# A change to a kernel

A Trainium2 kernel in Tile. Each change is traced through the code before it is run; then its result is given, and at the end why.

## The inputs

From the reference program:

~~~python
D_MODEL = 1024
BATCH = 1
SEQ = 512
DEPTH = 1
ROPE_THETA = 500000.0
NORM_EPS = 1e-6
MLA_HEADS = 8
MLA_NOPE = 64
MLA_ROPE = 32
MLA_V = 64
KV_LORA = 4 * MLA_V
Q_LORA = 3 * KV_LORA
ATTN_Q_BLOCK = 128
MOBA_HEADS = 8
MOBA_HD = 64
MOBA_ROT = MOBA_HD // 4
MOBA_BLOCK = 256
MOBA_TOPK = 3
MOBA_Q_CHUNK = 32
N_GROUPS = 4
EXPERTS_PER_GROUP = 8
N_EXPERTS = N_GROUPS * EXPERTS_PER_GROUP
EXPERT_TOPK = 2
EXPERT_FF = 256
EXPERT_BLOCK = 256
IN_SPLITS = (Q_LORA, KV_LORA, MLA_ROPE,
             MOBA_HEADS * MOBA_HD, MOBA_HEADS * MOBA_HD, MOBA_HEADS * MOBA_HD,
             D_MODEL, D_MODEL)
IN_WIDTH = sum(IN_SPLITS)
kernel_name = 'hybrid_mla_moba_hmoe_block'
_drawn_inputs = setup_inputs
def setup_inputs(seed: int = 0) -> dict:
    key = jax.random.key(seed)
    ks = jax.random.split(key, 20)
    f32 = jnp.float32
    L = DEPTH
    def dense(k, shape, fan_in):
        return jax.random.normal(k, shape, f32) * fan_in ** -0.5
    def gain(k, shape):
        return 1.0 + 0.02 * jax.random.normal(k, shape, f32)
    return {
        'x': jax.random.normal(ks[0], (BATCH, SEQ, D_MODEL), f32),
        'attn_norm': gain(ks[1], (L, D_MODEL)),
        'w_in': dense(ks[2], (L, D_MODEL, IN_WIDTH), D_MODEL),
        'q_norm': gain(ks[3], (L, Q_LORA)),
        'w_uq': dense(ks[4], (L, Q_LORA, MLA_HEADS * (MLA_NOPE + MLA_ROPE)), Q_LORA),
        'kv_norm': gain(ks[5], (L, KV_LORA)),
        'w_ukv': dense(ks[6], (L, KV_LORA, MLA_HEADS * (MLA_NOPE + MLA_V)), KV_LORA),
        'w_o_mla': dense(ks[7], (L, MLA_HEADS * MLA_V, D_MODEL), MLA_HEADS * MLA_V),
        'w_o_moba': dense(ks[8], (L, MOBA_HEADS * MOBA_HD, D_MODEL), MOBA_HEADS * MOBA_HD),
        'w_out': dense(ks[9], (L, D_MODEL, D_MODEL), D_MODEL),
        'ffn_norm': gain(ks[10], (L, D_MODEL)),
        'w_router_group': dense(ks[11], (L, D_MODEL, N_GROUPS), D_MODEL),
        'b_router_group': 0.01 * jax.random.normal(ks[12], (L, N_GROUPS), f32),
        'w_router_expert': dense(ks[13], (L, N_GROUPS, D_MODEL, EXPERTS_PER_GROUP), D_MODEL),
        'b_router_expert': 0.01 * jax.random.normal(ks[14], (L, N_GROUPS, EXPERTS_PER_GROUP), f32),
        'w_exp_gate': dense(ks[15], (L, N_EXPERTS, D_MODEL, EXPERT_FF), D_MODEL),
        'w_exp_up': dense(ks[16], (L, N_EXPERTS, D_MODEL, EXPERT_FF), D_MODEL),
        'w_exp_down': dense(ks[17], (L, N_EXPERTS, EXPERT_FF, D_MODEL), EXPERT_FF),
        'final_norm': gain(ks[18], (D_MODEL,)),
    }
def setup_inputs(seed=0):
    import zlib
    import numpy as np
    out = dict(_drawn_inputs(seed))
    spreads = {}
    factors = {'attn_norm': 4.088,
     'q_norm': 5.575,
     'kv_norm': 8.0,
     'b_router_group': 27.408,
     'b_router_expert': 29.28,
     'final_norm': 8.433,
     'ffn_norm': 8.0}
    for name, (base, spread) in spreads.items():
        noise = np.random.default_rng([zlib.crc32(name.encode()), seed]).standard_normal(out[name].shape)
        drawn = base * np.exp(spread * noise) if base else spread * noise
        out[name] = jnp.asarray(drawn.astype(out[name].dtype))
    for name, factor in factors.items():
        out[name] = (out[name] * factor).astype(out[name].dtype)
    return out
~~~

## The kernel

This version passes the check below. Parts that the changes do not touch are left out, as marked.

~~~python
import math
from contextlib import ExitStack
import numpy as np
import concourse.bass as bass
import concourse.tile as tile
from concourse import mybir
from concourse.masks import make_identity
F32 = mybir.dt.float32
F32R = mybir.dt.float32r
BF16 = mybir.dt.bfloat16
F16 = mybir.dt.float16
I32 = mybir.dt.int32
U32 = mybir.dt.uint32
AF = mybir.ActivationFunctionType
ALU = mybir.AluOpType
AX = mybir.AxisListType
PSUM = bass.MemoryType.PSUM
P = 128
T = 512
NT = T // P
D = 1024
KD = D // P
QL, KVL, KR = 768, 256, 32
CC = QL + KVL + KR
H = 8
EPS = 1e-6
NEG = -1e30
NE = 32
NH = 20
class Layer:
    def __init__(self, ctx, tc, io):
        self.ctx, self.tc, self.nc, self.io = ctx, tc, tc.nc, io
    def evac_split(self, hi, lo, ps):
        nc = self.nc
        nc.scalar.copy(hi, ps)
        return nc.vector.tensor_tensor(lo, ps, hi.bitcast(F32), ALU.subtract)
    def rstd(self, ss, n):
        nc = self.nc
        r = self.small.tile([P, 1], F32, name="rstd", tag="rstd", bufs=4)
        nc.gpsimd.tensor_scalar(r, ss, 1.0 / n, EPS, ALU.mult, ALU.add)
        nc.gpsimd.tensor_tensor(r, r, self.mhalf, ALU.pow)
        return r
    def load_raw(self, src, shape):
        raw = self.wp.tile([P, *shape], F32, name="wraw", tag="wraw")
        self.last_raw = self.nc.sync.dma_start(raw, src)
        return raw
    def split(self, raw, gain=None):
        nc = self.nc
        hi = self.wp.tile(list(raw.shape), F32R, name="whi", tag="whi")
        lo = self.wp.tile(list(raw.shape), F32R, name="wlo", tag="wlo")
        if gain is None:
            nc.scalar.copy(hi, raw)
            nc.vector.tensor_tensor(lo, raw, hi.bitcast(F32), ALU.subtract)
        else:
            for k in range(raw.shape[1]):
                g = gain[:, k:k + 1]
                nc.scalar.mul(hi[:, k], raw[:, k], g)
                nc.vector.scalar_tensor_tensor(lo[:, k], raw[:, k], g, hi[:, k].bitcast(F32), ALU.mult, ALU.subtract)
        return hi, lo
    def load_split(self, src, shape, gain=None):
        return self.split(self.load_raw(src, shape), gain)
    def half(self, name, dt=F32, shape=(2048,)):
        return self.big.tile([P] + list(shape), dt, name=name, tag="big")
    def ktiles(self, name, dt=F32, n=2):
        hs = [self.half(name, dt, (4, T)) for _ in range(n)]
        return hs
    def proj(self, w, groups, act_hi, act_lo, ncols, evac, gain):
        nc = self.nc
        ps = [self.acc.tile([P, 512], F32, name="pacc", tag="acc") for _ in range(NT)]
        ktot = sum(groups)
        k0 = 0
        for nk in groups:
            if self.first_w:
                hi, lo = self.first_w.pop(0)
            else:
                hi, lo = self.load_split(w(k0, nk), (nk, ncols), gain[:, k0:k0 + nk])
            for t in range(NT):
# ... lines 78 to 86 left out
    def rope(self, dst, src, cc, ss, nh, half, f):
        nc = self.nc
        r = 2 * half
        t1 = self.rw.tile([P, nh, r], F32, name="rope1", tag="rope1", bufs=1)
        t2 = self.rw.tile([P, nh, r], F32, name="rope2", tag="rope2", bufs=1)
        def mul(o, a, b):
            nc.vector.scalar_tensor_tensor(o, a, f, b.unsqueeze(1).to_broadcast([P, nh, b.shape[1]]),
                                           ALU.mult, ALU.mult)
        mul(t1, src, cc)
        mul(t2[:, :, 0:half], src[:, :, half:r], ss[:, 0:half])
        mul(t2[:, :, half:r], src[:, :, 0:half], ss[:, half:r])
        nc.vector.tensor_tensor(dst, t1, t2, ALU.add)
    def setup(self):
        nc, tc, ctx, io = self.nc, self.tc, self.ctx, self.io
        self.const = ctx.enter_context(tc.tile_pool(name="const", bufs=1, side="left"))
        self.small = ctx.enter_context(tc.tile_pool(name="small", bufs=1, side="left"))
        self.big = ctx.enter_context(tc.tile_pool(name="big", bufs=16, side="left"))
        c = self.const
        self.ident = c.tile([P, P], F32, name="ident")
        make_identity(nc, self.ident)
        self.mhalf = c.tile([P, 1], F32, name="mhalf")
        nc.gpsimd.memset(self.mhalf, -0.5)
    def load_consts(self):
        nc, io, c = self.nc, self.io, self.rw
        self.mask = c.tile([P, T], BF16, name="mask", bufs=1)
        self.after(nc.gpsimd.dma_start(self.mask, io["mask"]), self.started)
        self.rt = c.tile([P, NT, 96], F32, name="ropet", bufs=1)
        self.load_late(self.rt, io["rope"].rearrange("(t p) c -> p t c", p=P))
        self.ccA = [self.rt[:, t, 0:32] for t in range(NT)]
        self.ssA = [self.rt[:, t, 32:64] for t in range(NT)]
        self.ccB = [self.rt[:, t, 64:80] for t in range(NT)]
        self.ssB = [self.rt[:, t, 80:96] for t in range(NT)]
    def normed_T(self):
# ... lines 120 to 127 left out
        warm = self.mp.tile([P, 512], F32, name="ptr", tag="m")
        for i in range(12):
            nc.tensor.transpose(warm[:, 0:P], self.ident, self.ident)
        E = mybir.EngineType
# ... lines 132 to 156 left out
    def norm_factor(self, r, x, junk, n):
        nc = self.nc
        nc.scalar.activation(junk, x, AF.Square, accum_out=r)
        self.norm_power(r, n)
    def norm_power(self, r, n):
        nc = self.nc
        nc.gpsimd.tensor_scalar(r, r, 1.0 / n, EPS, ALU.mult, ALU.add)
        nc.gpsimd.tensor_tensor(r, r, self.mhalf, ALU.pow)
    def transpose_split(self, src, nblk, dst, k0, t):
        nc = self.nc
        g = 0
        while g < nblk:
            n = min(4 - (k0 + g) % 4, nblk - g)
            ps = self.mp.tile([P, 512], F32, name="ptr", tag="m")
# ... lines 171 to 177 left out
    def w_in_view(self, c0, nc_):
        w = self.io["w_in"][0]
        def v(k0, nk):
            return w[k0 * P:(k0 + nk) * P, c0:c0 + nc_].rearrange("(j p) f -> p j f", p=P)
        return v
    def mla_compress(self):
# ... lines 184 to 186 left out
        W = CC // 3
        for ch in range(3):
            c0 = ch * W
            def evac(t, ps, c0=c0):
                n = min(W, D - c0)
                r = self.r[:, 0, t:t + 1]
                nc.scalar.mul(craw[t // 2][:, t % 2, c0:c0 + n], ps[:, :n], r)
                if n < W:
                    self.rope(self.kr[:, t].unsqueeze(1), ps[:, n:W].unsqueeze(1), self.ccA[t], self.ssA[t], 1, 16, r)
            self.proj(self.w_in_view(c0, W), (4, 4) if ch else (2, 2, 4), *self.hT, W, evac, self.gx)
        self.cT = (self.ktiles("cThi", F32R), self.ktiles("cTlo", F32R))
        junk = self.half("junk2", F32, (2, D))
# ... lines 199 to 205 left out
        ps = self.mp.tile([P, 512], F32, name="ptr", tag="m")
# ... lines 207 to 210 left out
    def mla_qkv(self):
# ... lines 212 to 216 left out
        for ch in range(2):
            def evac(t, ps, ch=ch):
                pv = ps.rearrange("p (h c) -> p h c", c=128)
                kc = self.rw.tile([P, 4, 96], F32, name="kc", tag="rw")
                r = self.r[:, 2, t:t + 1]
                nc.vector.tensor_scalar(self.V[0][:, t, ch * 256:(ch + 1) * 256].rearrange("p (h c) -> p h c", c=64),
                                        pv[:, :, 64:128], r, None, ALU.mult)
                nc.scalar.mul(kc[:, :, 0:64], pv[:, :, 0:64], r)
                nc.gpsimd.tensor_copy(kc[:, :, 64:96], self.kr[:, t].unsqueeze(1).to_broadcast([P, 4, 32]))
                self.head_T(kc, self.kT[ch], t)
# ... lines 227 to 229 left out
        for ch in range(2):
            def evac(t, ps, ch=ch):
                pv = ps[:, :384].rearrange("p (h c) -> p h c", c=96)
                qr = self.rw.tile([P, 4, 96], F32, name="qr", tag="rw")
                r = self.r[:, 1, t:t + 1]
                nc.scalar.mul(qr[:, :, 0:64], pv[:, :, 0:64], r)
                self.rope(qr[:, :, 64:96], pv[:, :, 64:96], self.ccA[t], self.ssA[t], 4, 16, r)
                self.head_T(qr, self.qT[ch], t)
            self.proj(lambda k0, nk, ch=ch: wq[k0 * P:(k0 + nk) * P, ch * 384:(ch + 1) * 384]
                      .rearrange("(j p) f -> p j f", p=P), (3, 3), *self.cT, 384, evac, self.gc)
    def head_T(self, src, dst, t):
        nc = self.nc
        ps = self.mp.tile([P, 512], F32, name="ptr", tag="m")
        for h in range(4):
            nc.tensor.transpose(ps[0:96, h * P:(h + 1) * P], src[:, h], self.ident)
        nc.vector.tensor_copy(dst[0:96, :, t * P:(t + 1) * P],
                              ps[0:96].rearrange("p (a b) -> p a b", b=P))
    def moba_qkv(self):
# ... lines 248 to 250 left out
        for which in range(2):
            def evac(t, ps, which=which):
                pv = ps.rearrange("p (h c) -> p h c", c=64)
                qr = self.rw.tile([P, 8, 64], F32, name="qrb", tag="rw")
                r = self.r[:, 0, t:t + 1]
                nc.scalar.mul(qr[:, :, 16:64], pv[:, :, 16:64], r)
                self.rope(qr[:, :, 0:16], pv[:, :, 0:16], self.ccB[t], self.ssB[t], 8, 8, r)
                qf = qr.rearrange("p h c -> p (h c)")
                pt = self.mp.tile([P, 512], F32, name="ptr", tag="m")
                for m in range(4):
                    nc.tensor.transpose(pt[:, m * P:(m + 1) * P], qf[:, m * P:(m + 1) * P], self.ident)
                nc.vector.tensor_copy(self.QB[which][:, :, t * P:(t + 1) * P],
                                      pt.rearrange("p (a b) -> p a b", b=P))
            self.proj(self.w_in_view(CC + which * 512, 512), (4, 4), *self.hT, 512, evac, self.gx)
        def evac_v(t, ps):
            nc.scalar.mul(self.V[1][:, t, :], ps, self.r[:, 0, t:t + 1])
        self.proj(self.w_in_view(CC + 1024, 512), (4, 4), *self.hT, 512, evac_v, self.gx)
    def attention(self, br, pairs):
        nc = self.nc
        self.oT[br] = (self.half("oThi", F32R, (4, T)), self.half("oTlo", F32R, (4, T)))
        scale = (96 if br == 0 else 64) ** -0.5
        both = [self.acc.tile([P, 512], F32, name="pacc", tag="acc") for _ in range(2)] if br == 1 else None
        seen = None
        for m in pairs:
            O = self.op.tile([P, T], F32, name="O", tag="o")
            for i in range(NT):
                n = (i + 1) * P
                qs = slice(i * P, n)
                S = both or [self.mp.tile([P, 512], F32, name="S", tag="m") for _ in range(2)]
                for h in range(2):
                    if br == 0:
                        hh = 2 * m + h
                        q = self.qT[hh // 4][0:96, hh % 4, qs]
                        k = self.kT[hh // 4][0:96, hh % 4, 0:n]
                    else:
                        q = self.QB[0][64 * h:64 * h + 64, m, qs]
                        k = self.QB[1][64 * h:64 * h + 64, m, 0:n]
                    mm = nc.tensor.matmul(S[h][:, :n], q, k, start=True, stop=True)
                    if both and seen and h == 0:
                        self.after(mm, seen)
                PT = []
                for h in range(2):
                    E = self.rw.tile([P, T], F32, name="E", tag="E", bufs=4)
                    mx = self.small.tile([P, 1], F32, name="mx", tag="mx", bufs=8)
                    sm = self.small.tile([P, 1], F32, name="sm", tag="sm", bufs=8)
# ... lines 296 to 301 left out
                    pt = self.mp.tile([P, 512], F32, name="ptr", tag="m")
                    for k in range(i + 1):
                        nc.tensor.transpose(pt[:, k * P:(k + 1) * P], E[:, k * P:(k + 1) * P], self.ident)
                    ptb = self.rw.tile([P, T], F32, name="PT", tag="PT", bufs=3)
                    if h == 0:
                        nc.scalar.copy(ptb[:, :n], pt[:, :n])
                    else:
                        nc.vector.tensor_copy(ptb[:, :n], pt[:, :n])
                    PT.append(ptb)
                for k in range(i + 1):
                    for h in range(2):
                        hh = 2 * m + h
                        nc.tensor.matmul(O[64 * h:64 * h + 64, qs], self.V[br][:, k, hh * 64:(hh + 1) * 64],
                                         PT[h][:, k * P:(k + 1) * P], start=k == 0, stop=k == i)
            self.evac_split(self.oT[br][0][:, m], self.oT[br][1][:, m], O)
    def gate_T(self, c0):
        nc = self.nc
        G = self.ktiles("gate")
        for ch in range(4):
            hi, lo = self.load_split(self.w_in_view(c0 + ch * 256, 256)(0, KD), (KD, 256), self.gx)
            for dd in range(2):
                d = ch * 2 + dd
                ds = slice(dd * P, (dd + 1) * P)
                ps = self.acc.tile([P, 512], F32, name="pacc", tag="acc")
                for k in range(KD):
                    nc.tensor.matmul(ps, hi[:, k, ds], self.hT[0][k // 4][:, k % 4], start=k == 0, stop=False)
                    nc.tensor.matmul(ps, hi[:, k, ds], self.hT[1][k // 4][:, k % 4], start=False, stop=False)
                    nc.tensor.matmul(ps, lo[:, k, ds], self.hT[0][k // 4][:, k % 4], start=False, stop=k == KD - 1)
                nc.vector.tensor_tensor(G[d // 4][:, d % 4], ps, self.Rb, ALU.mult)
        return G
    def mix(self, Ga, Gb):
        nc, io = self.nc, self.io
        HT = T // 2
        self.mT = [[self.half(n, F32R, (KD, HT)) for _ in range(2)] for n in ("mThi", "mTlo")]
        for ch in range(4):
            cs = slice(ch * 256, (ch + 1) * 256)
            Wa = self.load_split(io["w_o_mla"][0][:, cs].rearrange("(j p) f -> p j f", p=P), (4, 256))
            Wb = self.load_split(io["w_o_moba"][0][:, cs].rearrange("(j p) f -> p j f", p=P), (4, 256))
            for dd in range(2):
                d = ch * 2 + dd
                ds = slice(dd * P, (dd + 1) * P)
                gs = []
                for G, W, br in ((Ga, Wa, 0), (Gb, Wb, 1)):
                    g = G[d // 4][:, d % 4]
                    gs.append(g)
                    nc.scalar.activation(g, g, AF.Sigmoid)
                    ps = self.acc.tile([P, 512], F32, name="pacc", tag="acc")
                    for k in range(4):
                        nc.tensor.matmul(ps, W[0][:, k, ds], self.oT[br][0][:, k], start=k == 0, stop=False)
                        nc.tensor.matmul(ps, W[0][:, k, ds], self.oT[br][1][:, k], start=False, stop=False)
                        nc.tensor.matmul(ps, W[1][:, k, ds], self.oT[br][0][:, k], start=False, stop=k == 3)
                    nc.vector.tensor_tensor(g, g, ps, ALU.mult)
                nc.vector.tensor_tensor(gs[0], gs[0], gs[1], ALU.add)
                for h in range(2):
                    m, hi, lo = gs[0][:, h * HT:(h + 1) * HT], self.mT[0][h][:, d], self.mT[1][h][:, d]
                    nc.scalar.copy(hi, m)
                    nc.vector.tensor_tensor(lo, m, hi.bitcast(F32), ALU.subtract)
    def attn_out(self):
        nc, io = self.nc, self.io
        x2 = [self.half("x2", F32, (2, D)) for _ in range(2)]
        self.x2 = [x2[t // 2][:, t % 2] for t in range(NT)]
        for t in range(NT):
            nc.sync.dma_start(self.x2[t], io["x"][0, t * P:(t + 1) * P, :])
        w = io["w_out"][0].rearrange("(j p) f -> p j f", p=P)
        def mm(ps, t, k, hi, lo):
            ah, al = (self.mT[i][t // 2][:, k, (t % 2) * P:(t % 2 + 1) * P] for i in range(2))
            nc.tensor.matmul(ps, ah, hi, start=k == 0, stop=False)
            nc.tensor.matmul(ps, ah, lo, start=False, stop=False)
            nc.tensor.matmul(ps, al, hi, start=False, stop=k == KD - 1)
        def add(t, ps, cs):
            nc.vector.tensor_tensor(self.x2[t][:, cs], self.x2[t][:, cs], ps, ALU.add)
        ps = [self.acc.tile([P, 512], F32, name="pacc", tag="acc") for _ in range(NT)]
        for g in range(2):
            hi, lo = self.load_split(w[:, 4 * g:4 * g + 4, 0:512], (4, 512))
            for t in range(NT):
                for k in range(4):
                    mm(ps[t], t, 4 * g + k, hi[:, k], lo[:, k])
                if g == 1:
                    add(t, ps[t], slice(0, 512))
        self.x2T = self.bl.tile([P, D], F32, name="x2T", tag="t4", bufs=1).rearrange("p (h c) -> p h c", h=2)
        ws = [self.load_split(w[:, :, c:c + 256], (KD, 256)) for c in (512, 768)]
        self.junk = self.bl.tile([P, D], F32, name="junk", tag="xg", bufs=1)
        self.hot = self.bl.tile([P, T], F32, name="hot", tag="S", bufs=1).rearrange("p (t s) -> p t s", s=P)
        units = [(p, t) for p in range(2) for t in range(NT)]
        lg = self.op.tile([P, T], F32, name="O", tag="o")
        self.lg = lg[:, 0:160].rearrange("p (t c) -> p t c", c=40)
        self.ix = lg[:, 160:176]
        E = mybir.EngineType
        with self.tc.manual_schedule(engines={E.PE, E.DVE, E.Activation, E.Pool}):
            R, last = {}, []
            for u in range(len(units) + 2):
                here = u < len(units)
                cur = R.get(u - 1)
                old = R.pop(u - 2, None)
                if here:
                    p, t = units[u]
                    hi, lo = ws[p]
                    ps = self.acc.tile([P, 512], F32, name="pacc", tag="acc")[:, 0:256]
                    for k in range(0, 3):
                        mm(ps, t, k, hi[:, k], lo[:, k])
                if u == len(units):
                    self.rows_T = [self.acc.tile([P, 512], F32, name="pacc", tag="acc") for _ in range(2)]
                    self.take_rows(0, range(4))
                if u == 2:
                    nc.scalar.activation(self.small.tile([P, 1], F32, name="exp"), self.x2[0][:, 0:1], AF.Exp, scale=0.0)
                if cur:
                    cur.squares()
                    cur.transposes()
                if old and old.p:
                    old.exps()
                if here:
                    for k in range(3, 6):
                        mm(ps, t, k, hi[:, k], lo[:, k])
                if u == len(units):
                    self.take_rows(0, range(4, 6))
                if old and old.p:
                    old.ranks()
                if u == len(units):
                    self.take_rows(0, range(6, 8))
                if cur:
                    cur.products()
                if cur and cur.p:
                    cur.choose_group()
                if u == len(units):
                    self.take_rows(1, range(8))
                    self.take_rows(2, range(8))
                if u == len(units) + 1:
                    for t in range(NT - 1):
                        last[t].slots()
                    self.take_rows(3, range(8))
                if here:
                    for k in range(6, KD):
                        mm(ps, t, k, hi[:, k], lo[:, k])
                    add(t, ps, slice(512 + 256 * p, 768 + 256 * p))
                    R[u] = Route(self, p, t)
                if cur and cur.p:
                    cur.choose_experts()
                    last.append(cur)
                if u == len(units):
                    self.rows = self.clean_rows()
                if u == len(units) + 1:
                    self.first_rows()
                if old and old.p:
                    old.places()
                    old.weights()
            self.last_slots = last[-1].slots
            nc.scalar.dma_start(self.Wd.rearrange("(t p) c -> p t c", p=P), self.W)
    def first_rows(self):
        nc = self.nc
        self.xT0 = self.new_xT()
        for g in range(2):
            self.scale_T(self.rows_T[g], self.xT0, g, 2)
        nc.scalar.activation(self.small.tile([P, 1], F32, name="silu"), self.mhalf, AF.Silu)
        self.xf = self.const.tile([P, NE // 2], F32, name="xf")
        self.xi = self.const.tile([P, NE // 2], I32, name="xi")
    def tokens(self):
        nc = self.nc
        self.last_slots()
        nc.vector.tensor_copy(self.xf, self.ix)
        nc.vector.tensor_scalar(self.xi, self.xf, 1024.0, None, ALU.add)
    def take_rows(self, t, blocks):
        for j in blocks:
            self.nc.tensor.matmul(self.rows_T[j // 4][:, j % 4 * P:(j % 4 + 1) * P],
                                  self.x2[t].rearrange("s (p j) -> s j p", j=KD)[:, j], self.hot[:, t],
                                  start=j % 4 == 0 and t == 0, stop=t == NT - 1, skip_group_check=True)
    def take_weights(self):
        nc = self.nc
        ps = self.mp.tile([P, 512], F32, name="ptr", tag="m")[:, 0:NE + 1]
        for t in range(NT):
            nc.tensor.matmul(ps, self.hot[:, t], self.W[:, t], start=t == 0, stop=t == NT - 1)
        return self.slot_weights(0, ps, nc.vector)
    def clean_rows(self):
        rows = self.new_rows()
        for r in rows:
            self.nc.gpsimd.memset(r, 0.0)
        return rows
    def new_rows(self):
        return (self.bl.tile([P, D], F32, name="xg", tag="xg", bufs=1),
                self.bl.tile([P, NE + 1], F32, name="wg", tag="wg", bufs=2))
    def load_late(self, dst, src):
        self.after(self.nc.sync.dma_start(dst, src), self.first_raw)
    def route_setup(self):
        nc, tc, io, c = self.nc, self.tc, self.io, self.const
        self.dram = dp = self.ctx.enter_context(tc.tile_pool(name="dram", bufs=1, space=bass.MemoryType.DRAM))
        self.x2d = dp.tile([T, D], F32, name="x2d")
        self.Wd = dp.tile([T, NE + 1], F32, name="Wd")
        self.wr = c.tile([P, KD, 40], F32, name="wr")
        nc.gpsimd.memset(self.wr, 0.0)
        self.load_late(self.wr[:, :, 0:4], io["w_router_group"][0].rearrange("(j p) g -> p j g", p=P))
        for g in range(4):
            self.load_late(self.wr[:, :, 8 + 8 * g:16 + 8 * g],
                              io["w_router_expert"][0, g].rearrange("(j p) e -> p j e", p=P))
        self.gpj = c.tile([P, KD], F32, name="gpj")
        self.load_late(self.gpj, io["ffn_norm"][0].rearrange("(p j) -> p j", p=P))
        gcol = c.tile([P, KD], F32, name="gcol")
        self.load_late(gcol, io["ffn_norm"][0].rearrange("(j p) -> p j", p=P))
        nc.vector.tensor_scalar(self.gpj, self.gpj, 32.0, None, ALU.mult)
        nc.vector.tensor_scalar(gcol, gcol, 32.0, None, ALU.mult)
        nc.vector.tensor_tensor(self.wr, self.wr, gcol.unsqueeze(2).to_broadcast([P, KD, 40]), ALU.mult)
        self.rb = c.tile([P, 40], F32, name="rb")
        nc.gpsimd.memset(self.rb, -3e38)
        self.load_late(self.rb[:, 0:4], io["b_router_group"][0:1, :].to_broadcast([P, 4]))
        self.load_late(self.rb[:, 8:40], io["b_router_expert"].rearrange("o g e -> o (g e)")
                          .to_broadcast([P, 32]))
        self.rc = c.tile([P, 33 + NT], F32, name="rc")
        self.load_late(self.rc, io["rconst"])
        self.iota32 = self.rc[:, 0:32]
        self.slot = self.rc[:, 32:33]
        self.token = self.rc[:, 33:33 + NT]
        self.tri = c.tile([P, 2, P], F16, name="tri")
        self.after(nc.gpsimd.dma_start(self.tri, io["tri"]), self.started)
        self.tm = c.tile([P, T], F16, name="tm")
        self.after(nc.gpsimd.dma_start(self.tm, io["tm"]), self.started)
        self.M = c.tile([P, NT, NE], F16, name="M")
        self.sq = c.tile([P, 2, NT], F32, name="sq")
        self.W = c.tile([P, NT, NE + 1], F32, name="W")
        self.iotaU = c.tile([P, NE], U32, name="iotaU")
        nc.vector.tensor_copy(self.iotaU, self.iota32)
    def new_w(self):
        i = self.nw % NH
        self.nw += 1
        if i == 0:
            return self.bl.tile([P, 2048], F32, name="w", tag="w", bufs=1)
        pool, tag = {11: (self.wp, "wraw"), 12: (self.wp, "wraw"), 13: (self.wp, "whi"), 14: (self.wp, "wlo"),
                     19: (self.wp, "wlo")}.get(i, (self.big, "big"))
        return pool.tile([P, 2048], F32, name="w", tag=tag)
    def load(self, dst, src):
        d = self.nc.sync.dma_start(dst, src)
        if len(self.loads) >= 2:
            self.after(d, self.loads[-2])
        self.loads.append(d)
    def load_w(self, src, how):
        w = self.new_w()
        self.load(w, src.rearrange(how, p=P))
        return w
    def after(self, inst, earlier):
        self.tc.add_manual_dep(_ins(inst), _ins(earlier).name,
                               mybir.DependencyInfo(mybir.DependencyClass.Sync, mybir.DependencyReason.DATA),
                               reason="loads in flight")
    def load_gu(self, q):
        io = self.io
        ws = [[self.load_w(io[n][0, 2 * q + e], "(p j) f -> p (j f)") for e in range(2)]
              for n in ("w_exp_gate", "w_exp_up")]
        return list(zip(*ws))
    def load_d(self, q):
        if q == NE // 2 - 1:
            ws = [self.new_w() for _ in range(2)]
            for h in range(2):
                hs = slice(h * 512, h * 512 + 512)
                for e in range(2):
                    src = self.io["w_exp_down"][0, 2 * q + e].rearrange("(p j) d -> p j d", p=P)
                    self.load(ws[e].rearrange("p (j d) -> p j d", j=2)[:, :, hs], src[:, :, hs])
            return ws
        return [self.load_w(self.io["w_exp_down"][0, 2 * q + e], "(p j) d -> p (j d)") for e in range(2)]
    def row_index(self):
        return self.small.tile([P, 1], I32, name="xi", tag="xi", bufs=4)
    def gather_rows(self, xi, rows=None):
        nc = self.nc
        xg, wg = rows or self.new_rows()
        for dst, src in ((xg, self.x2d), (wg, self.Wd)):
            nc.gpsimd.indirect_dma_start(out=dst, out_offset=None, in_=src,
                                         in_offset=bass.IndirectOffsetOnAxis(ap=xi, axis=0),
                                         bounds_check=T - 1, oob_is_err=False)
        return xg, wg
    def slot_weights(self, q, wg, eng):
        sw = self.small.tile([P, 2], F32, name="sw", tag="sw", bufs=3)
        for e in range(2):
            es = slice(64 * e, 64 * e + 64)
            eng.tensor_copy(sw[es, 0:1], wg[es, 2 * q + e:2 * q + e + 1])
        eng.tensor_copy(sw[:, 1:2], wg[:, NE:NE + 1])
        return sw[:, 0:1], sw[:, 1:2]
    def gathered_T(self, xg, xT, g):
        nc = self.nc
        ps = self.mp.tile([P, 512], F32, name="ptr", tag="m")
        for j in range(4):
            nc.tensor.transpose(ps[:, j * P:(j + 1) * P], xg.rearrange("s (p j) -> s j p", j=KD)[:, g * 4 + j], self.ident)
        self.scale_T(ps, xT, g, 2 * (1 - g))
    def scale_T(self, ps, xT, g, n):
        nc = self.nc
        gains = self.gpj[:, g * 4:g * 4 + 4]
        for j in range(n):
            nc.scalar.mul(xT[:, g * 4 + j], ps[:, j * P:(j + 1) * P], gains[:, j:j + 1])
        nc.vector.tensor_tensor(xT[:, g * 4 + n:g * 4 + 4], ps[:, n * P:].rearrange("p (a b) -> p a b", b=P),
                                gains[:, n:4].unsqueeze(2).to_broadcast([P, 4 - n, P]), ALU.mult)
    def new_xT(self):
        return self.bl.tile([P, D], F32, name="xT", tag="t4", bufs=1).rearrange("p (a b) -> p a b", b=P)
    def gate_up(self, gu, xT, r, between):
        nc = self.nc
        GU = [self.gp.tile([P, T], F32, name=n, tag=n) for n in ("G", "U")]
        a = self.bl.tile([P, 256], F32, name="a", tag="a", bufs=1)
# ... lines 592 to 604 left out
    def act_T(self, a, ps):
        nc = self.nc
        for j in range(2):
            nc.tensor.transpose(ps[:, j * P:(j + 1) * P], a[:, j * P:(j + 1) * P], self.ident)
        aT = a.rearrange("p (a b) -> p a b", b=P)
        nc.scalar.copy(aT, ps.rearrange("p (a b) -> p a b", b=P))
        return aT
    def down(self, wd, aT, sw, half):
        return self.down_split(self.down_products(wd, aT, half), sw, half)
    def down_products(self, wd, aT, half):
        nc = self.nc
        yp = self.yp.tile([P, 512], F32, name="yp", tag="y")
        for j in range(2):
            for e in range(2):
                es = slice(64 * e, 64 * e + 64)
                nc.tensor.matmul(yp[es], aT[:, j, es], wd[e][:, j * D + half * 512:j * D + half * 512 + 512],
                                 start=j == 0, stop=j == 1)
        return yp
    def down_split(self, yp, sw, half):
        nc = self.nc
        yh, yl = (self.yhl[:, (2 * half + i) * 512:(2 * half + i + 1) * 512] for i in range(2))
        nc.scalar.mul(yh, yp, sw)
        nc.vector.scalar_tensor_tensor(yl, yp, sw, yh.bitcast(F32), ALU.mult, ALU.subtract)
        return yh, yl
    def one_hot(self, xf):
        S = self.bl.tile([P, T], F32R, name="S", tag="S", bufs=1)
        self.nc.vector.tensor_scalar(S, self.tm, xf, None, ALU.is_equal)
        return S
    def combine(self, S, y, half, t):
        nc = self.nc
        hs = slice(half * 512, half * 512 + 512)
        cp = self.cp.tile([P, 512], F32, name="cp", tag="c")
        nc.tensor.matmul(cp, S[:, t * P:(t + 1) * P], y[0], start=True, stop=False)
        nc.tensor.matmul(cp, S[:, t * P:(t + 1) * P], y[1], start=False, stop=True)
        nc.vector.tensor_tensor(self.x2[t][:, hs], self.x2[t][:, hs], cp, ALU.add)
    def experts(self):
        nc, tc = self.nc, self.tc
        NP = NE // 2
# ... lines 643 to 645 left out
        self.yhl = self.wp.tile([P, 2048], F32R, name="yhl", tag="whi")
        with tc.manual_schedule(engines={mybir.EngineType.PE, mybir.EngineType.Pool}):
            xT, sw, xg = {0: self.xT0}, {}, {}
            S, y, todo = None, None, []
            for q in range(NP):
                if q > 0 and q + 2 < NP:
                    wgu[q + 2], wd[q + 2] = self.load_gu(q + 2), self.load_d(q + 2)
                    if q + 2 == NP - 1:
# ... lines 654 to 656 left out
                def some(n):
                    for _ in range(min(n, len(todo))):
                        self.combine(S, y[todo[0][0]], *todo[0])
                        todo.pop(0)
                def between(j):
                    if q == 0 and j == 2:
                        self.tokens()
                        xg[1] = self.gather_rows(self.xi[:, 1:2], self.rows)
                    if q == 0 and j == 4:
                        sw[0] = self.take_weights()
                    if q == 0 and j == 9:
                        self.count_blocks()
                    if j % 2 and 3 <= j <= 13:
                        some(1)
                a = self.gate_up(wgu.pop(q), xT.pop(q), lambda: sw[q][1], between)
# ... lines 672 to 680 left out
                S = self.one_hot(self.xf[:, q:q + 1])
# ... lines 682 to 684 left out
                if q == NP - 1:
                    self.last(S, dn, aT, sw[q][0])
                    break
                for h in range(2):
                    y[h] = self.down(dn, aT, sw[q][0], h)
    def last(self, S, dn, aT, sw):
        E = mybir.EngineType
        self.out = [self.big.tile([P, 2, D], F32, name="fin", tag="big") for _ in range(2)]
# ... lines 693 to 706 left out
    def load_final(self):
        nc = self.nc
        self.fin = self.big.tile([P, 2, D], F32, name="fin", tag="big")
        nc.sync.dma_start(self.fin[:, 0], self.io["final_norm"].unsqueeze(0).to_broadcast([P, D]))
    def final_squares(self, t):
        ss = self.small.tile([P, 1], F32, name="ss", tag="ss", bufs=4)
        self.nc.scalar.activation(self.fin[:, 1], self.x2[t], AF.Square, accum_out=ss)
        self.rf[t] = self.rstd(ss, D)
    def final_scale(self, t):
        o = self.out[t // 2][:, t % 2]
        self.nc.vector.scalar_tensor_tensor(o, self.x2[t], self.rf[t], self.fin[:, 0], ALU.mult, ALU.mult)
        self.nc.sync.dma_start(self.io["out"][0, t * P:(t + 1) * P, :], o)
    def count_blocks(self):
        nc, c = self.nc, self.const
        ps = self.mp.tile([P, 512], F32, name="ptr", tag="m")
        for u in range(NT):
            nc.tensor.matmul(ps[0:1, 0:NE], self.tri[:, 1, 0:1], self.M[:, u], start=u == 0, stop=u == NT - 1)
        most, nb, ge = (c.tile([1, n], F32, name=m) for m, n in (("most", 1), ("nb", 1), ("ge", NE)))
        nc.vector.tensor_reduce(most, ps[0:1, 0:NE], AX.X, ALU.max)
        nc.vector.scalar_tensor_tensor(ge, self.iota32[0:1], 64.0, most.to_broadcast([1, NE]), ALU.mult, ALU.is_lt,
                                       accum_out=nb)
        self.nblk = c.tile([1, 1], I32, name="nblk")
        nc.vector.tensor_copy(self.nblk, nb)
    def overflow(self):
        nc, tc, io, c = self.nc, self.tc, self.io, self.const
        n = nc.values_load(self.nblk, min_val=0, max_val=T // 64, skip_runtime_bounds_check_because="at most 512 tokens")
        with tc.If(n > 1):
            ov = [self.half("ov", F32, (2048,)) for _ in range(6)]
            zb = self.half("zb", F16, (T,))
            st = self.half("st", F32, (2,))
            slot, ecol = st[:, 0:1], st[:, 1:2]
            zd = self.dram.tile([NE, T], F16, name="Zd")
            zs = self.half("zs", F16, (T,))[0:NE]
            zp = self.mp.tile([P, 512], F32, name="ptr", tag="m")[0:NE]
            for t in range(NT):
                for u in range(t + 1):
                    nc.tensor.matmul(zp[:, t * P:(t + 1) * P], self.M[:, u], self.tri[:, int(u < t)],
                                     start=u == 0, stop=u == t)
            nc.scalar.copy(zs, zp)
            nc.sync.dma_start(zd, zs)
            nc.gpsimd.tensor_copy(slot, self.slot)
            with tc.For_i(1, n):
                nc.gpsimd.tensor_scalar(slot, slot, 64.0, None, ALU.add)
                for e in range(2):
                    nc.gpsimd.memset(ecol[64 * e:64 * e + 64], float(e))
                with tc.For_i(0, NE, 2) as e0:
                    self.overflow_pair(e0, ov, zb, slot, ecol, zd)
            for t in range(NT):
                self.final_squares(t)
                self.final_scale(t)
    def overflow_pair(self, e0, ov, zb, slot, ecol, zd):
        nc, io = self.nc, self.io
        rows = self.new_rows()
        for r in rows:
            nc.gpsimd.memset(r, 0.0)
        for e in range(2):
            es = slice(64 * e, 64 * e + 64)
            for i, n in enumerate(("w_exp_gate", "w_exp_up", "w_exp_down")):
                nc.sync.dma_start(ov[3 * e + i], io[n][0, bass.ds(e0 + e, 1)].rearrange("o (p j) f -> p (o j f)", p=P))
            nc.sync.dma_start(zb[es], zd[bass.ds(e0 + e, 1)].to_broadcast([64, T]))
        xf = self.small.tile([P, 1], F32, name="xf", tag="xf", bufs=6)
        hit = self.mp.tile([P, 512], F32, name="ptr", tag="m")
        nc.vector.scalar_tensor_tensor(hit, zb, slot, self.tm, ALU.is_equal, ALU.mult, accum_out=xf)
        xi = self.row_index()
        nc.gpsimd.tensor_scalar(xi, xf, 1024.0, None, ALU.add)
        xg, wg = self.gather_rows(xi, rows)
        sw = self.small.tile([P, 1], F32, name="sw", tag="sw", bufs=3)
        nc.vector.scalar_tensor_tensor(hit[:, 0:NE], self.iota32, ecol, wg[:, 0:NE], ALU.is_equal, ALU.mult, accum_out=sw)
        nc.gpsimd.tensor_scalar(ecol, ecol, 2.0, None, ALU.add)
        xT = self.new_xT()
        for g in range(2):
            self.gathered_T(xg, xT, g)
        aT = self.act_T(*self.gate_up([(ov[3 * e], ov[3 * e + 1]) for e in range(2)], xT, lambda: wg[:, NE:NE + 1], lambda j: None))
        S = self.one_hot(xf)
        for h in range(2):
            y = self.down([ov[2], ov[5]], aT, sw, h)
            for t in range(NT):
                self.combine(S, y, h, t)
    def run(self):
        tc, ctx = self.tc, self.ctx
        self.oT = [None, None]
        self.nw, self.loads, self.rf = 0, [], {}
        PS = dict(space=PSUM, reuse_waits="tile")
        SB = dict(reuse_waits="tile")
        self.wp = ctx.enter_context(tc.tile_pool(name="wp", bufs=2, side="right", **SB))
        with ExitStack() as a:
            self.acc = a.enter_context(tc.tile_pool(name="acc", bufs=4, **PS))
            self.mp = a.enter_context(tc.tile_pool(name="mp", bufs=3, **PS))
            self.op = a.enter_context(tc.tile_pool(name="op", bufs=1, **PS))
            with tc.tile_pool(name="rw", bufs=2, side="left", **SB) as self.rw:
                self.normed_T()
                self.load_consts()
                self.mla_compress()
                self.route_setup()
                self.mla_qkv()
                self.attention(0, range(4))
                self.moba_qkv()
                self.attention(1, range(4))
            self.bl = ctx.enter_context(tc.tile_pool(name="bl", bufs=3, side="left", **SB))
            Ga = self.gate_T(CC + 1536)
            Gb = self.gate_T(CC + 2560)
            self.mix(Ga, Gb)
            self.attn_out()
        self.gp = ctx.enter_context(tc.tile_pool(name="gp", bufs=1, **PS))
        self.yp = ctx.enter_context(tc.tile_pool(name="yp", bufs=2, **PS))
        self.cp = ctx.enter_context(tc.tile_pool(name="cp", bufs=2, **PS))
        self.mp = ctx.enter_context(tc.tile_pool(name="mp2", bufs=2, **PS))
        self.experts()
        self.overflow()
def _ins(x):
    return getattr(x, "ins", x)
class Route:
    def __init__(self, L, p, t):
        self.L, self.nc, self.p, self.t = L, L.nc, p, t
        self.x2 = L.x2[t]
        self.cols = ((0, 768), (768, D))[p]
        self.ts = slice(t * P, (t + 1) * P)
    def tmp(self, name, shape, dt=F32):
        return self.L.small.tile([P] + shape, dt, name=name, tag=name, bufs=4 if name == "AB" else 2)
    def squares(self):
        nc, L = self.nc, self.L
        c0, c1 = self.cols
        ss = L.sq[:, self.p, self.t:self.t + 1]
        nc.scalar.activation(L.junk[:, c0:c1], self.x2[:, c0:c1], AF.Square, accum_out=ss)
        nc.scalar.dma_start(L.x2d[self.ts, c0:c1], self.x2[:, c0:c1])
        if self.p == 0:
            nc.gpsimd.tensor_scalar(ss, ss, EPS * D, None, ALU.add)
    def transposes(self):
        nc, L = self.nc, self.L
        self.xT = []
        c0, c1 = self.cols
        for a in range(c0, c1, 512):
            n = min(512, c1 - a)
            ps = L.mp.tile([P, 512], F32, name="ptr", tag="m")
            for j in range(n // P):
                nc.tensor.transpose(ps[:, j * P:(j + 1) * P], self.x2[:, a + j * P:a + (j + 1) * P], L.ident)
            xT = L.x2T[:, (a // 512 + self.p) % 2, 0:n]
            nc.scalar.copy(xT, ps[:, 0:n])
            self.xT += [(a // P + j, xT[:, j * P:(j + 1) * P]) for j in range(n // P)]
    def products(self):
        L = self.L
        self.lg = L.lg[:, self.t]
        for j, xT in self.xT:
            self.nc.tensor.matmul(self.lg, xT, L.wr[:, j], start=j == 0 and self.t == 0, stop=j == KD - 1,
                                  skip_group_check=True)
    def choose_group(self):
        nc, L, t = self.nc, self.L, self.t
        self.W = L.W[:, t]
        self.r = self.W[:, NE:NE + 1]
        nc.gpsimd.tensor_tensor(self.r, L.sq[:, 1, t:t + 1], L.sq[:, 0, t:t + 1], ALU.add)
        nc.gpsimd.tensor_tensor(self.r, self.r, L.mhalf, ALU.pow)
        self.lv = self.tmp("lv", [40])
        nc.vector.scalar_tensor_tensor(self.lv, self.lg, self.r, L.rb, ALU.mult, ALU.add)
        self.g8, gi = self.tmp("g8", [8]), self.tmp("gi", [8], U32)
        nc.vector.max(self.g8, self.lv[:, 0:8])
        nc.vector.max_index(gi, self.g8, self.lv[:, 0:8])
        mk = self.tmp("mk", [4])
        nc.vector.tensor_tensor(mk, L.iotaU[:, 0:4], gi[:, 0:1].to_broadcast([P, 4]), ALU.not_equal)
        self.es = self.tmp("es", [32])
        nc.vector.scalar_tensor_tensor(self.es.rearrange("p (g e) -> p g e", g=4),
                                       mk.unsqueeze(2).to_broadcast([P, 4, 8]), NEG,
                                       self.lv[:, 8:40].rearrange("p (g e) -> p g e", g=4), ALU.mult, ALU.add)
    def choose_experts(self):
        nc, L = self.nc, self.L
        self.v8, vi = self.tmp("v8", [8]), self.tmp("vi", [8], U32)
        nc.vector.max(self.v8, self.es)
        nc.vector.max_index(vi, self.v8, self.es)
        self.Mk = self.tmp("Mk", [2, NE])
        nc.vector.tensor_tensor(self.Mk, L.iotaU.unsqueeze(1).to_broadcast([P, 2, NE]),
                                vi[:, 0:2].unsqueeze(2).to_broadcast([P, 2, NE]), ALU.is_equal)
        nc.vector.tensor_tensor(L.M[:, self.t], self.Mk[:, 0], self.Mk[:, 1], ALU.add)
        self.f = self.tmp("f", [8])
        nc.gpsimd.tensor_scalar(self.f[:, 0:1], self.g8[:, 0:1], -1.0, None, ALU.mult)
        nc.gpsimd.tensor_scalar(self.f[:, 1:2], self.v8[:, 0:1], -1.0, None, ALU.mult)
    def ranks(self):
        nc, L, t = self.nc, self.L, self.t
        N = L.mp.tile([P, 512], F32, name="ptr", tag="m")[:, 0:NE]
        for u in range(t + 1):
            nc.tensor.matmul(N, L.tri[:, int(u < t)], L.M[:, u], start=u == 0, stop=u == t)
        self.at(L.hot[:, t].rearrange("p (e s) -> p e s", e=2), N[:, 0:2])
        self.N = N
    def at(self, out, n):
        slots = self.L.tm[:, 0:64].unsqueeze(1).to_broadcast([P, 2, 64])
        self.nc.vector.scalar_tensor_tensor(out, slots, 2049.0, n.unsqueeze(2).to_broadcast([P, 2, 64]),
                                            ALU.add, ALU.is_equal)
    def places(self):
        nc, L, t, N = self.nc, self.L, self.t, self.N
        n = self.tmp("n", [2])
        for c in range(2):
            nc.vector.scalar_tensor_tensor(self.es, self.Mk[:, c], 1.0, N, ALU.mult, ALU.mult, accum_out=n[:, c:c + 1])
        self.at(self.AB[:, :, 0:64], n)
    def slots(self):
        nc, L, t = self.nc, self.L, self.t
        for e in range(2):
            for c in range(2):
                nc.tensor.matmul(L.ix[64 * e:64 * e + 64], self.AB[:, c, 0:64],
                                 self.AB[:, c, 64:96].rearrange("p (q e) -> p e q", e=2)[:, e],
                                 start=False, stop=t == NT - 1 and c == 1, skip_group_check=True)
    def exps(self):
        nc, f = self.nc, self.f
        self.AB = self.tmp("AB", [2, 96], F16)
        nc.scalar.mul(self.AB[:, :, 64:96], self.Mk, self.L.token[:, self.t:self.t + 1])
        nc.scalar.activation(f[:, 3:4], self.v8[:, 1:2], AF.Exp, bias=f[:, 1:2], scale=1.0)
        nc.scalar.activation(self.tmp("eg", [4]), self.lv[:, 0:4], AF.Exp, bias=f[:, 0:1], scale=1.0,
                             accum_out=f[:, 2:3])
    def weights(self):
        nc, f = self.nc, self.f
        sg, e2, den = (f[:, i:i + 1] for i in range(2, 5))
        w = f[:, 6:8]
        nc.vector.scalar_tensor_tensor(den, e2, 1.0, sg, ALU.add, ALU.mult)
        nc.vector.reciprocal(w[:, 0:1], den)
        nc.vector.tensor_tensor(w[:, 1:2], w[:, 0:1], e2, ALU.mult)
        W = self.W[:, 0:NE]
        nc.vector.tensor_scalar(W, self.Mk[:, 0], w[:, 0:1], None, ALU.mult)
        nc.vector.scalar_tensor_tensor(W, self.Mk[:, 1], w[:, 1:2], W, ALU.mult, ALU.add)
def shape_consts():
    out = {}
    def tab(half):
        e = (-np.arange(half, dtype=np.float32) / np.float32(half)).astype(np.float32)
        inv = np.power(np.float32(500000.0), e).astype(np.float32)
        ang = np.arange(T, dtype=np.float32)[:, None] * inv[None, :]
        c, s = np.cos(ang).astype(np.float32), np.sin(ang).astype(np.float32)
        return [c, c, -s, s]
    out["rope"] = np.ascontiguousarray(np.concatenate(tab(16) + tab(8), axis=1))
    q = np.arange(P)[:, None]
    c = np.arange(T)[None, :]
    out["mask"] = np.where(c <= q + 384, np.float32(0), np.float32(NEG)).astype(np.float32)
    tri = np.ones((P, 2, P), np.float32)
    tri[:, 0] = np.arange(P)[:, None] <= np.arange(P)[None, :]
    tri[:, 0] += 1024.0 * np.eye(P)
    out["tri"] = tri
    rc = np.zeros((P, 33 + NT), np.float32)
    rc[:, 0:32] = np.arange(32)
    rc[:, 32] = 1025 + np.arange(P) % 64
# ... lines 941 to 944 left out
INS = ("x", "attn_norm", "w_in", "q_norm", "w_uq", "kv_norm", "w_ukv", "w_o_mla", "w_o_moba", "w_out",
       "ffn_norm", "w_router_group", "b_router_group", "w_router_expert", "b_router_expert",
       "w_exp_gate", "w_exp_up", "w_exp_down", "final_norm")
def body(tc, io):
    with ExitStack() as ctx:
        L = Layer(ctx, tc, io)
        L.setup()
        L.run()
def kernel(**inputs):
# ... lines 954 to 959 left out
    for n, a in data.items():
        arrays[f"in_{n}_dram"] = a = np.ascontiguousarray(a)
        io[n] = nc.dram_tensor(f"in_{n}_dram", a.shape, mybir.dt.from_np(a.dtype), kind="ExternalInput").ap()
    io["out"] = nc.dram_tensor("out_0_dram", (1, T, D), F32, kind="ExternalOutput").ap()
# ... lines 964 to 968 left out
~~~

## The check

Each version is built for the chip and then run in the instruction-level simulator with its race detector on. The run must end, and the outputs must be finite and agree with the reference within bounds. A version can fail by a data race, a semaphore race, a deadlock, NaN or inf, wrong values, a read of memory that it has not written, or a refusal by the build. The simulator fills memory that was never written with NaN and refuses most reads of bytes that still belong to an earlier tile. Tile gives a tile its slot at its first write; tiles of one tag take their slots in the order in which the code first writes them, while other ready work may be reordered; a deadlock over slots is found when the kernel is built. The race detector takes semaphore waits and drains, with what follows from them, as order. Queue order serves between TensorE's matmuls and transposes, except in the row-tile case below; on another engine it does not order a compute instruction's write after an earlier compute instruction's read, whatever the distance. It also counts as data races, when nothing orders them, two engines on one PSUM bank and 32-partition quadrant, reads included; two matmuls from different row tiles of one tiling mode into one bank and quadrant; and two Pool instructions in which different Q7 cores both read or both write the same 16 partitions, the cores being counted from each operand's start partition. A wait on an engine's compute instruction covers its earlier compute instructions. Most reads of SBUF or PSUM bytes last written under another tensor's name are refused, padding included.

## Change 1, to the kernel above

~~~diff
--- before.py
+++ after.py
@@ -420,7 +420,7 @@
                     self.take_rows(0, range(6, 8))
                 if cur:
                     cur.products()
-                if cur and cur.p:
+                if cur and cur.p and t < NT - 1:
                     cur.choose_group()
                 if u == len(units):
                     self.take_rows(1, range(8))
@@ -435,15 +435,19 @@
                     add(t, ps, slice(512 + 256 * p, 768 + 256 * p))
                     R[u] = Route(self, p, t)
                 if cur and cur.p:
+                    if t == NT - 1:
+                        cur.choose_group()
                     cur.choose_experts()
                     last.append(cur)
                 if u == len(units):
+                    last[1].weights()
                     self.rows = self.clean_rows()
                 if u == len(units) + 1:
                     self.first_rows()
                 if old and old.p:
                     old.places()
-                    old.weights()
+                    if old.t != 1:
+                        old.weights()
             self.last_slots = last[-1].slots
             nc.scalar.dma_start(self.Wd.rearrange("(t p) c -> p t c", p=P), self.W)
     def first_rows(self):
~~~

### Trace

1. The diff, hunk by hunk.
 - Hunk 1: `choose_group()` stays in its early place only when `t < NT - 1`. It touches small-pool tags lv, g8, gi, mk, es, the tiles `L.W` and `L.sq`, and the PSUM logits `L.lg`.
 - Hunk 2a: with `t == NT - 1`, `choose_group()` runs just before `choose_experts()`.
 - Hunk 2b: at u == 8, `last[1].weights()` is added after `choose_experts()`. It reads tiles Mk and f and writes `L.W[:, 1]`.
 - Hunk 2c: `old.weights()` is skipped for `old.t == 1`.

2. Is `t` the tile of `cur` in the new tests? It is the loop variable left by `p, t = units[u]`, so it names the current unit. `cur` has p = 1 at u = 5, 6, 7, 8 with cur.t = 0, 1, 2, 3. The values of t there are 1, 2, 3, and at u = 8 a stale 3, since `for t in range(NT - 1)` rebinds it only at u = 9. So cur.t 0 and 1 go early, 2 and 3 go late, and each runs exactly once. At u = 9 `cur` is None. The naming is odd but the coverage is complete.

3. Does the late `choose_group()` still find its inputs? It reads `self.lg`, set in `cur.products()` earlier in the same trip, and `L.sq[:, 1, t:t + 1]` from `cur.squares()`. The next matmuls into the lg bank are in the next trip's `products()`. At u = 7 the DVE meets `add(t, ...)` first, whose matmuls precede it on PE, so nothing there waits on the logits in reverse. `choose_experts()` follows and reads `self.es` and `self.g8`, written just before. `exps()` reads lv one trip later. Closed.

4. Does the removal drop or repeat a `weights()` call? `old` has p = 1 at u = 6, 7, 8, 9 with old.t = 0, 1, 2, 3. Calls now come at u = 6 (t 0), u = 8 (t 1 by hunk 2b), u = 8 (t 2) and u = 9 (t 3). `last` gets t 0..3 at u = 5..8, so `last[1]` is t = 1. All four are written before `nc.scalar.dma_start(self.Wd...)`. Values are covered.

5. What do the delayed reads keep alive? `weights()` reads `self.Mk[:, 0]`, `self.Mk[:, 1]` and `f[:, 2:5]`. `tmp` gives `bufs=4 if name == "AB" else 2`, so Mk and f have two slots each. First writes of Mk are in `choose_experts()`:
 - u = 5: t 0, slot 0.
 - u = 6: t 1, slot 1. Later in this trip `old.weights()` ends t 0.
 - u = 7: t 2 takes slot 0, already free. t 1 is read by `exps()` and `places()`, but its `weights()` is now skipped.
 - u = 8: t 3 needs a slot.

6. Is a slot free at u = 8? Slot 1 holds Mk of t 1, whose last reader is now `last[1].weights()`, below `cur.choose_experts()` in the same trip. Slot 0 holds Mk of t 2, whose `places()` and `weights()` come as `old` at the end of the trip. Both tiles still have readers ahead in the code. Previously `old.weights()` at u = 7 ended t 1, so slot 1 was free here.

7. Could reordering let the late reader go first? The block is inside `manual_schedule(engines={E.PE, E.DVE, E.Activation, E.Pool})`, which holds these engines to the written order. The write of Mk t 3 is `nc.vector.tensor_tensor(self.Mk, ...)`, and the reads in `last[1].weights()` are `nc.vector.tensor_scalar(W, self.Mk[:, 0], ...)` and the `scalar_tensor_tensor` after it. Both sides are on DVE. In that written order the write stands in front of the read that must release its slot. The write waits for the release, and the release waits for an instruction behind the write.

8. The f tag has the same shape: `nc.gpsimd.tensor_scalar(self.f[:, 0:1], ...)` for t 3 on Pool needs slot 1, while f of t 1 is read by the DVE in `last[1].weights()`, behind the blocked Mk write. It adds a second wait to the same knot. The other two-slot tags do not join it: es and lv of t 1 end with `places()` and `exps()` at u = 7, before the late `choose_group()` of t 3.

9. Other new accesses: operands and engines are unchanged, and `L.W[:, 1]` is a permanent tile with its own columns. No bank pairing changes beyond what Tile orders.

10. Weighing: steps 2 to 4 close. Steps 6 and 7 give a cycle on every schedule, because both Mk slots are occupied and the release is behind the waiting write on the same engine. The forecast is a slot deadlock found when the kernel is built, before any value is computed.

Verdict before the run: it deadlocks (chance of passing: 4 in 100).

### Result

The version deadlocked.

~~~text
DeadlockException: Deadlock detected!
Tile f_4303 (needed by I-4304, InstTensorScalarPtr from kernel.py::883) is waiting for a slot of tag 'f' (without tag= or offset=, a tile's tag is its name) of pool 'small' (bufs=2); all of that tag's slots are held by f_4159, f_4233.
Tile Mk_4300 (needed by I-4301, InstTensorTensor from kernel.py::879) is waiting for a slot of tag 'Mk' (without tag= or offset=, a tile's tag is its name) of pool 'small' (bufs=2); all of that tag's slots are held by Mk_4156, Mk_4230.
Tile w_4547 (needed by I-4548, InstDMACopy from kernel.py::533) is waiting for a slot of tag 'w' (without tag= or offset=, a tile's tag is its name) of pool 'bl' (bufs=1); all of that tag's slots are held by w_4392.
Tile w_4549 (needed by I-4550, InstDMACopy from kernel.py::533) is waiting for a slot of tag 'big' of pool 'big' (bufs=16); all of that tag's slots are held by w_4394, w_4396, w_4398, w_4400, w_4402, w_4404, w_4406, w_4408, w_4410, w_4412, w_4422, w_4424, w_4426, w_4543, x2_3694, x2_3695.
If the tiles on a line above must be live at the same time, raise bufs= for their tag or give some of them another tag.
  line 968, in kernel: with tile.TileContext(nc) as tc:
~~~

## Trying a fix

Steps 6 to 8 found this fault. Mk_4300 and f_4303 are tile 3's; Mk_4156 and f_4159 are tile 1's, Mk_4230 and f_4233 tile 2's, counted by order. `last[1].weights()` must precede `cur.choose_experts()`. The `w` and `big` lines are likely later loads stuck behind the stalled engines.

~~~diff
--- before.py
+++ after.py
@@ -438,8 +438,9 @@
                     if t == NT - 1:
                         cur.choose_group()
+                    if u == len(units):
+                        last[1].weights()
                     cur.choose_experts()
                     last.append(cur)
                 if u == len(units):
-                    last[1].weights()
                     self.rows = self.clean_rows()
                 if u == len(units) + 1:
~~~

At u = 8 `last` already holds tiles 0, 1 and 2, so `last[1]` is still tile 1. Its final reads of Mk and f now precede tile 3's first writes, with only tile 2's copies live beside them, so two slots suffice. Its inputs come from `exps()` at u = 7. The late `choose_group()` and the delayed `weights()` stay. The remaining risk is a fault in the late placement that the deadlock hid; lv, es, g8 and v8 of tile 1 end earlier, so it looks small. Chance of passing: 93 in 100.

The patched version passed the check.

The run confirms the patch: with tile 1's last reads first, two slots suffice. It cures the fault for the check; the patched version was not run on a chip. It gives up only having tile 3's `choose_experts()` ahead of tile 1's `weights()`. "must precede" holds only with two slots; a larger count in `tmp` is another place to mend. "Its inputs come from `exps()` at u = 7" is false of Mk, written by `choose_experts()` at u = 6.

## Why change 1 failed

Under a fixed order, a tile's first write can take a slot only if the last use of the tile that holds it is not ordered behind that write. The rule comes from the message and the check's slot description. Before the change, `old.weights()` at u = 7 was the last reader of tile 1's Mk and f, so their slots were free for tile 3 at u = 8.

On a chip. The build stops while the instructions are being ordered, so no program exists and nothing reaches a chip.

The trace in hindsight. The forecast was right. Step 6 decided it, by finding both Mk slots still awaiting readers at u = 8, and step 7 put tile 1's last readers behind the waiting write. Step 8 added f, which the message also lists.

Step 3 says "The next matmuls into the lg bank are in the next trip's `products()`". That fails after u = 8: `cur` is None at u = 9, and the next matmuls into that bank are those of `slots()`, which write `L.ix`, a slice of the same `lg` tile. The verdict does not rest on it, and the patched version passes with the late `choose_group()` in place.

The result bears out step 7 on reordering.

To carry over. When a call that holds the last use of rotating tiles is moved later under a fixed order, count, for each tag it uses, the tiles already live at each first write that it now comes after. Those whose last use is ordered behind that write must be fewer than that tag's `bufs`.
